# A change to a kernel

A Trainium2 kernel in raw Bass for eight cores. Each change is traced through the code before it is run; then its result is given, and at the end why.

## The inputs

From the reference program:

~~~python
D_MODEL = 1024
BATCH = 8
SEQ = 2048
DEPTH = 2
A_DILATION_PAIRS = ((128, 1), (512, 4), (2048, 16))
A_GROUPS = len(A_DILATION_PAIRS)
A_HEADS = 4
A_HEAD_DIM = 128
A_QK_WIDTH = A_GROUPS * A_HEADS * A_HEAD_DIM
A_OUT_WIDTH = A_HEADS * A_HEAD_DIM
A_BLOCK = 128
ROPE_THETA = 10000.0
NEG_INF = -1e30
B_WIDTH = 512
B_KERNEL = 31
C_WIDTH = D_MODEL
C_KERNEL = 3
FFN_HIDDEN = -(-8 * D_MODEL // (3 * 256)) * 256
PLE_DIM = 256
N_EVEN = (DEPTH + 1) // 2
N_ODD = DEPTH // 2
DN_ALPHA = float((2 * DEPTH) ** 0.25)
DN_BETA = float((8 * DEPTH) ** -0.25)
LN_EPS = 1e-5
EVEN_IN_WIDTH = 3 * A_QK_WIDTH + 2 * B_WIDTH
EVEN_OUT_WIDTH = A_OUT_WIDTH + B_WIDTH
kernel_name = "hybrid_dilated_attn_conformer_shortconv_deepnorm"
def setup_inputs(seed: int = 0) -> dict:
    key = jax.random.key(seed)
    ks = jax.random.split(key, 19)
    d = D_MODEL
    def nrm(k, shape, scale):
        return jax.random.normal(k, shape, jnp.float32) * scale
    return {
        "x": nrm(ks[0], (BATCH, SEQ, d), 1.0),
        "p": nrm(ks[1], (DEPTH, BATCH, SEQ, PLE_DIM), 1.0),
        "even_w_in": nrm(ks[2], (N_EVEN, d, EVEN_IN_WIDTH), d ** -0.5),
        "even_w_out": nrm(ks[3], (N_EVEN, EVEN_OUT_WIDTH, d), EVEN_OUT_WIDTH ** -0.5 * DN_BETA),
        "conf_conv_w": nrm(ks[4], (N_EVEN, B_KERNEL, B_WIDTH), B_KERNEL ** -0.5),
        "conf_conv_b": nrm(ks[5], (N_EVEN, B_WIDTH), 0.02),
        "conf_ln_g": 1.0 + nrm(ks[6], (N_EVEN, B_WIDTH), 0.02),
        "conf_ln_b": nrm(ks[7], (N_EVEN, B_WIDTH), 0.02),
        "odd_w_in": nrm(ks[8], (N_ODD, d, 3 * C_WIDTH), d ** -0.5),
        "odd_conv_w": nrm(ks[9], (N_ODD, C_KERNEL, C_WIDTH), C_KERNEL ** -0.5),
        "odd_w_out": nrm(ks[10], (N_ODD, C_WIDTH, d), C_WIDTH ** -0.5 * DN_BETA),
        "ln_mix_g": 1.0 + nrm(ks[11], (DEPTH, d), 0.02),
        "ln_mix_b": nrm(ks[12], (DEPTH, d), 0.02),
        "ln_ffn_g": 1.0 + nrm(ks[13], (DEPTH, d), 0.02),
        "ln_ffn_b": nrm(ks[14], (DEPTH, d), 0.02),
        "ffn_w_in": nrm(ks[15], (DEPTH, d, 2 * FFN_HIDDEN), d ** -0.5),
        "ffn_w_out": nrm(ks[16], (DEPTH, FFN_HIDDEN, d), FFN_HIDDEN ** -0.5 * DN_BETA),
        "ple_w_proj": nrm(ks[17], (DEPTH, PLE_DIM, d), PLE_DIM ** -0.5),
        "ple_w_gate": nrm(ks[18], (DEPTH, d, d), d ** -0.5),
    }
~~~

## The kernel

This version passes the check below. Parts that the changes do not touch are left out, as marked.

~~~python
import numpy as np
import concourse.bass as bass
import concourse.mybir as mybir
from concourse.bass_utils import run_bass_kernel_spmd
F32 = mybir.dt.float32
BF16 = mybir.dt.bfloat16
AF = mybir.ActivationFunctionType
ALU = mybir.AluOpType
T = 2048
D = 1024
NT = 16
FF = 2816
NF = 22
# ... lines 14 to 17 left out
K = 1024
BASE = 16512
R_A = BASE
R_B = R_A + 64 * K
R_C = R_B + 32 * K
# ... lines 23 to 25 left out
MISC = RING + 16 * K
FG = [(0, 4), (4, 8), (8, 12), (12, 16), (16, 22)]
UNITS = [(0, 0), (0, 2), (0, 1), (1, 2), (1, 1), (1, 0)]
PLACE = [0, 1, 2, 1, 2, 0]
# ... lines 30 to 112 left out
        kind = word.rstrip("0123456789.")
# ... lines 114 to 118 left out
def build():
    nc = bass.Bass("TRN2", target_bir_lowering=False)
    def din(name, shape):
        return nc.dram_tensor(name, list(shape), F32, kind="ExternalInput").ap()
# ... lines 123 to 137 left out
    lmb_d = din("ln_mix_b", [2, D])
    lfg_d = din("ln_ffn_g", [2, D])
    lfb_d = din("ln_ffn_b", [2, D])
    fwin_d = din("ffn_w_in", [2, NF, 128, 8, 256])
    fwout_d = din("ffn_w_out", [2, 128, NF, D])
    pwp_d = din("ple_w_proj", [2, 128, 2, D])
    pwg_d = din("ple_w_gate", [2, 128, 8, D])
    rope_d = din("rope", [4, 64, 2, 512])
# ... lines 146 to 151 stand in the diff
    def sb2(name, shape, dt, off, step):
        return [sb("%s%d" % (name, i), shape, dt, off + i * step) for i in range(2)]
    x_tok = sb("x_tok", [128, NT, D], F32, R_A)
# ... lines 155 to 160 left out
    xT = sb("xT", [128, 8, T], BF16, R_B)
# ... lines 162 to 196 left out
    ring = [sb("ring%d" % i, [128, 8, 256], BF16, RING + i * 4 * K) for i in range(4)]
    wqkv = ring + sb2("wx", [128, 8, 256], BF16, R_A + 32 * K, 4 * K)
    cursor = [MISC]
# ... lines 200 to 211 left out
    off_dg0 = cursor[0]
    sgt = [misc("sgt%d" % i, [128, 512], F32) for i in range(2)]
    ctmp = [misc("ctmp%d" % i, [128, 512], F32) for i in range(2)]
# ... lines 215 to 221 stand in the diff
    ccbB = sb("ccbB", [128, 512], F32, off_dg1)
    ext = sb2("ext", [128, 8, 256], BF16, off_dg1, 4 * K)
    L0b = sb("La3", [128, 256], F32, off_dg1)
# ... lines 225 to 231 stand in the diff
    L1 = [sb("Lb%d" % i, [128, 4, 2, 256], F32, R_A + o * K) for i, o in enumerate((8, 16, 40, 48))]
    cst = sb("cst", [128, 16, 6], F32, cursor[0] + 4 * K + 512)
# ... lines 234 to 239 stand in the diff
    mhalf, warm = mhalf2[:, 0:1], mhalf2[:, 1:2]
    ST = misc("ST", [128, 6, 16, 4], F32)
    assert cursor[0] <= 229376, cursor[0]
    PD = [nc.alloc_psum_tensor("pd%d" % i, [128, 1024], F32) for i in range(3)]
    PTB = [nc.alloc_psum_tensor("ptb%d" % i, [128, 1024], BF16) for i in range(2)]
    def half(i):
        return PD[i // 2][:, (i % 2) * 512:(i % 2) * 512 + 512]
    sem = nc.alloc_semaphore
# ... lines 248 to 270 left out
    d_wmix, d_lnp1, d_lnp1b, d_lnp2 = sem("d_wmix"), sem("d_lnp1"), sem("d_lnp1b"), sem("d_lnp2")
    pe_mo, dve_res, dve_mv1 = sem("pe_mo"), sem("dve_res"), sem("dve_mv1")
    pool_rs1, act_ln1 = sem("pool_rs1"), sem("act_ln1")
    dve_xg1, dve_aff1 = sem("dve_xg1"), sem("dve_aff1")
    act_cast1, pe_tr1, act_xT1 = sem("act_cast1"), sem("pe_tr1"), sem("act_xT1")
    d_wfo = [sem("d_wfo%d" % i) for i in range(2)]
    d_rx = [sem("d_rx%d" % i) for i in range(2)]
    d_ple = sem("d_ple")
# ... lines 279 to 284 stand in the diff
    pe_gate, act_sig, pe_proj, dve_sig = sem("pe_gate"), sem("act_sig"), sem("pe_proj"), sem("dve_sig")
    act_cast3, pe_tr3, act_xT3 = sem("act_cast3"), sem("pe_tr3"), sem("act_xT3")
    d_out = [sem("d_out%d" % i) for i in range(4)]
    dve_ub0, pe_ob, pe_oc, pe_oh = sem("dve_ub0"), sem("pe_ob"), sem("pe_oc"), sem("pe_oh")
    d_ext = [sem("d_ext%d" % i) for i in range(2)]
# ... lines 290 to 295 stand in the diff
    PE_ORDER, ACT_ORDER, DVE_ORDER, POOL_ORDER, SP_ORDER = orders()
    LEAD = [(u % 4, u // 4) for u in range(16)]
    AMID = {8: 0, 10: 1, 12: 2, 14: 3}
    def end_units(s):
        n = s - NT + 4
        return [n] if NT <= s < NT + 4 else []
    def layer_order(l):
# ... lines 303 to 315 left out
        for pi in range(4):
# ... lines 317 to 319 left out
        for c in range(5):
            q = c - 1
            if c < 4:
                for f in range(*FG[4]):
                    out.append(("in", f, c))
                    if q >= 0 and f >= 18:
                        out.append(("tr2", 4 * q + f - 18, 0))
                    if l == 0 and c >= 2 and f in (16, 20, 21):
                        out.append(("tr3", 4 * (q - 1) + {16: 1, 20: 2, 21: 3}[f], 0))
# ... lines 329 to 336 stand in the diff
                t = 4 * q + i
                if l == 1 and t == NT - 1:
# ... lines 339 to 353 stand in the diff
    TURNS = [[u for u in o if u[0][:2] != "tr"] for o in ORDER]
    SCORED = sum(k == "oc" or k == "in" for k, v in PE_ORDER[:PE_ORDER.index(("s", 47))])
    def pairs_of(turns, late, first):
        pairs, held = {}, [(first + i) % 3 for i in range(3)]
# ... lines 358 to 372 left out
        kind, a, b = u
# ... lines 374 to 386 left out
    def hidden_tile(l, f, tc):
        i = LEAD.index((f, tc)) if f < 4 else 16
        if i < 4:
            return pT[i // 2][:, i % 2, :]
        if l == 0 and i < 8:
# ... lines 392 to 399 stand in the diff
        l = int(k >= 28)
        return pe_fi, 88 * l + max(IN_NO[k - FK[l], tc] for tc in range(4)) + 1
    def h_done(l, pi, tc):
        return 88 * l + max(IN_NO[f, tc] for f in range(*FG[pi])) + 1
# ... lines 404 to 421 left out
        kind, v = BEFORE[u]
# ... lines 423 to 431 left out
    def tensor_program(pe):
# ... lines 433 to 645 left out
        def mixer_out(t, part):
# ... lines 647 to 659 left out
                                   rhs=WmixE[:, f, hf * 512:(hf + 1) * 512], start=(f == 4), stop=(f == 3))
            if part:
# ... lines 662 to 669 stand in the diff
            else:
                w_in = ringx[f - 20]
# ... lines 672 to 677 left out
        def norm_back(l, t):
            n = 16 * l + t
            pe.wait_ge(act_cast1, n + 1)
            if n == 0:
                pe.wait_ge(act_u, 48)
            else:
                pe.wait_ge(act_xT1, n)
            if l == 1 and t == 0:
                pe.wait_ge(act_xT3, 16)
            transpose_tile(castt[t % 2], 1, 8).then_inc(pe_tr1, 1)
        def odd_back(t):
            pe.wait_ge(act_cast3, t + 1)
            if t == 0:
                pe.wait_ge(act_xT1, 16)
            else:
                pe.wait_ge(act_xT3, t)
            transpose_tile(castd[t % 2], 1, 8).then_inc(pe_tr3, 1)
# ... lines 695 to 727 left out
        def odd_third(w, n, j, tc, bank):
# ... lines 729 to 738 left out
            for d in range(8):
                mm = pe.matmul(bank, lhsT=src[:, d, j2 * 128:(j2 + 1) * 128],
                               rhs=xT[:, d, tc * 512:(tc + 1) * 512], start=(d == 0), stop=(d == 7))
            return mm
        def layer_tail(l):
            o = 16 * l
            if l == 1:
                pe.wait_ge(d_wmix, 80)
# ... lines 747 to 755 stand in the diff
                elif kind == "mo":
                    t = a
                    if t % 4 == 0:
                        pe.wait_ge(dve_y, 29 + t // 4)
                    if t < 3:
                        pe.wait_ge(dve_u, (31, 32, 32)[t])
                        pe.wait_ge(dve_y, (29, 31, 32)[t])
# ... lines 763 to 770 left out
                elif kind == "out":
                    pi, t = a, b
                    nf = FG[pi][1] - FG[pi][0]
                    if t == 0:
                        pe.wait_ge(d_wfo[pi % 2], 16 * (3 * l + pi // 2 + 1))
# ... lines 776 to 780 left out
                    elif t % 4 == 0:
                        pe.wait_ge(dve_h, h_done(l, pi, t // 4))
                    turns = [(hf, ff) for hf in range(2) for ff in range(nf)]
                    if fresh:
                        turns = [(hf, ff) for hf in range(2) for ff in range(5)] + [(0, 5), (1, 5)]
# ... lines 786 to 792 stand in the diff
                    mm.then_inc(pe_fo, 1)
                elif kind == "gate":
                    t = a
# ... lines 796 to 802 stand in the diff
                                           rhs=Wpg[:, c, hf * 512:(hf + 1) * 512], start=(c == 0), stop=(c == 7))
                        if l == 1 and t == NT - 1:
                            mm.then_inc(pe_gate, 1)
                    if l == 0 or t < NT - 1:
                        mm.then_inc(pe_gate, 1)
# ... lines 808 to 823 left out
                elif kind == "odb":
                    j, tc = a, b
                    odd_third(2, OD_NO[j, tc], j, tc, bank[:, 0:512]).then_inc(pe_ob, 1)
        def short_conv_rest():
            for n in range(8, 32):
                j, tc = divmod(n, 4)
                if n == 8:
                    pe.wait_ge(dve_y, 7)
# ... lines 832 to 834 left out
                if n == 9:
                    pe.wait_ge(dve_y, 8)
# ... lines 837 to 839 left out
                else:
                    pe.wait_ge(dve_y, max(n - 1, 8))
                odd_third(2, n, j, tc, odd_half(n, 2)).then_inc(pe_ob, 1)
# ... lines 843 to 852 left out
    def scalar_program(act):
        def v_move(n, i):
# ... lines 855 to 859 left out
            act.activation(out=Vb[n % 2][:, 2 * i:2 * i + 2, :], in_=bank.rearrange("p (b n) -> p b n", b=2),
                           func=AF.Copy).then_inc(act_v, 1)
        def load_first(c):
            act.dma_start(out=wf[0][:, 4 * c:4 * c + 4], in_=ewin_d[0, 0, :, 4 * c:4 * c + 4, :]).then_inc(d_wf[c], 16)
        def round_x(c):
            q, i = divmod(c, 4)
            act.wait_ge(d_xf[q % 2][i], 16 * (q // 2 + 1))
            act.activation(out=xT[:, 2 * i:2 * i + 2, q * 512:(q + 1) * 512], in_=xf[q % 2][:, 2 * i:2 * i + 2, :],
                           func=AF.Copy).then_inc(act_cx, 1)
# ... lines 869 to 888 left out
        def store_statistics(u):
# ... lines 890 to 894 left out
            dst, src = scs[hp][PLACE[u] - 1], ST[:, u]
            if g == 1:
                dst = dst.rearrange("(n p r) f -> p n (r f)", p=128, r=4)
                src = src.rearrange("p (n r) f -> p n (r f)", r=4)
            else:
                dst = dst.rearrange("(p r) f -> p (r f)", p=128)
# ... lines 901 to 954 left out
        def even_mixer():
# ... lines 956 to 962 left out
            act.activation(out=wqkv[2][:, 0:4], in_=wf[1][:, 0:4], func=AF.Copy).then_inc(act_cw, 1)
            for kind, v in ACT_ORDER:
# ... lines 965 to 968 left out
                elif kind == "rc":
                    cs = slice(v * 512, (v + 1) * 512)
                    act.wait_ge(*d_rope[v])
                    act.activation(out=rcs[64:128, :, cs], in_=rcs[0:64, :, cs], func=AF.Copy).then_inc(act_rc, 1)
                elif kind == "wg":
                    act.wait_ge(d_xf[0][v], 48)
                    act.activation(out=Wglu[:, 2 * v:2 * v + 2, 0:512], in_=xf[0][:, 2 * v:2 * v + 2, :],
                                   func=AF.Copy).then_inc(act_cg, 1)
# ... lines 977 to 1008 left out
        def squares(l, t):
# ... lines 1010 to 1013 left out
            act.activation(out=xT[:, :, t * 128:(t + 1) * 128], in_=x_tok[:, t, :].rearrange("p (c n) -> p c n", c=8),
                           func=AF.Square, bias=mv[:, t, 3:4], accum_out=mv[:, t, 1:2]).then_inc(act_ln1, 1)
        def cast1(l, t):
            n = 16 * l + t
            act.wait_ge(dve_aff1, n + 1)
# ... lines 1019 to 1029 stand in the diff
            act.activation(out=xT[:, :, t * 128:(t + 1) * 128], in_=PTB[1][:].rearrange("p (c n) -> p c n", c=8),
                           func=AF.Copy).then_inc(act_xT3, 1)
        def norm_slot(s):
# ... lines 1033 to 1040 stand in the diff
            for n in end_units(s):
                silu(1, *LEAD[n])
        def cast2(l, t):
            n, dst = 16 * l + t, gate_tile(l, t)
            act.wait_ge(dve_aff2, n + 1)
            if l == 0 and t >= 12:
# ... lines 1047 to 1060 stand in the diff
            if t >= 2:
                act.wait_ge(pe_tr3, t - 1)
            act.activation(out=castd[t % 2][:], in_=x_tok[:, t, :], func=AF.Copy).then_inc(act_cast3, 1)
        def odd_copy(n, bank):
# ... lines 1065 to 1067 left out
            act.activation(out=sgt[n % 2][:], in_=bank, func=AF.Copy).then_inc(act_oc, 1)
        def sigmoid(l, t):
            act.wait_ge(pe_gate, 16 * l + t + 1)
            if t >= 2:
                act.wait_ge(dve_x3, 16 * l + t - 1)
            if l == 1 and t == NT - 1:
                for hf in range(2):
                    act.wait_ge(pe_gate, 32 + hf)
# ... lines 1076 to 1080 left out
        def odd_early(j2, tc):
            odd_copy(OD_NO[j2, tc], PD[PAIR[0]["od", j2, tc]][:, 0:512])
        def embedding(l):
            for c in range(5):
                q = c - 1
                if c < 4:
                    for f in range(*FG[4]):
                        if l == 0 and q >= 1:
                            if f in (18, 19):
                                cast3(4 * (q - 1) + f - 16)
                            if f in (16, 17):
                                xT3_move(4 * (q - 1) + f - 16)
                        silu(l, f, c)
                        if q >= 0 and 17 <= f < 21:
                            cast2(l, 4 * q + f - 17)
                        if l == 0 and q >= 1 and f >= 20:
# ... lines 1097 to 1130 stand in the diff
        even_mixer()
        for l in range(2):
            if l == 1:
                for s in range(NT + 8):
# ... lines 1135 to 1144 left out
    def vector_program(dve):
        def rope(n, i, part):
# ... lines 1147 to 1157 left out
            if part == 0:
                dve.tensor_tensor(out=rt2[:, 1, :], in0=bank, in1=rcs[:, 1, cs], op=ALU.mult).then_inc(dve_rope, 1)
            else:
                dve.scalar_tensor_tensor(out=rt2[:, 0, :], in0=bank, scalar=-1.0, in1=rcs[:, 1, cs], op0=ALU.mult,
                                         op1=ALU.mult).then_inc(dve_rope, 1)
# ... lines 1163 to 1276 left out
        def round_weights(c):
            dve.wait_ge(d_wf[c], 16)
            src = (wf[0][:, 0:4], wf[0][:, 4:8], wfk[0][:], wfk[1][:], wf[1][:, 0:4], wf[1][:, 4:8])[c]
            dst = wqkv[c // 2][:, c % 2 * 4:c % 2 * 4 + 4]
# ... lines 1281 to 1344 left out
        def affine1(l, t):
            n, xt = 16 * l + t, x_tok[:, t, :]
            if t == 0:
                dve.wait_ge(d_lnp1, 16 * (l + 1))
                dve.wait_ge(d_lnp1b, 16 * (l + 1))
            dve.wait_ge(act_ln1, n + 1)
            dve.scalar_tensor_tensor(out=xt, in0=xt, scalar=mv[:, t, 3:4], in1=lnp1g[l][:], op0=ALU.add,
# ... lines 1352 to 1358 stand in the diff
            dve.wait_ge(dve_mv2, 16 * l + t + 1)
            dve.scalar_tensor_tensor(out=xt, in0=xt, scalar=mv[:, t, 0:1], in1=lnp2[:, 0, :], op0=ALU.subtract,
                                     op1=ALU.mult).then_inc(dve_xg2, 1)
        def shift2(l, t):
            xt = x_tok[:, t, :]
# ... lines 1364 to 1367 left out
        def hidden(l, f, tc):
            n = 88 * l + IN_NO[f, tc]
            pi = next(i for i, (f0, f1) in enumerate(FG) if f0 <= f < f1)
            dve.wait_ge(act_silu, n + 1)
            ht = hidden_tile(l, f, tc)
            if pi == 4 and f == 16:
                dve.wait_ge(pe_fo, 80 * l + 64 + 4 * tc)
            elif pi > 0 and f == FG[pi][0]:
                dve.wait_ge(pe_fo, 80 * l + 16 * (pi - 1) + 4 * tc + 4)
# ... lines 1377 to 1380 left out
            dve.tensor_tensor(out=ht, in0=PD[PAIR[l]["in", f, tc]][:, 512:1024], in1=sgt[n % 2][:],
                              op=ALU.mult).then_inc(dve_h, 1)
        def accumulate(l, pi, t):
            n = 80 * l + 16 * pi + t
            xt = x_tok[:, t, :]
            bank = PD[PAIR[l]["out", pi, t]]
            dve.wait_ge(pe_fo, n + 1)
            if pi == 0:
                dve.wait_ge(dve_aff1, 16 * l + t + 1)
                dve.wait_ge(act_cast1, 16 * l + t + 1)
                dve.scalar_tensor_tensor(out=xt, in0=xt, scalar=ALPHA, in1=bank[:], op0=ALU.mult,
                                         op1=ALU.add).then_inc(dve_acc, 1)
            else:
                dve.wait_ge(dve_acc, n - 15)
                dve.tensor_tensor(out=xt, in0=xt, in1=bank[:], op=ALU.add).then_inc(dve_acc, 1)
        def residual(l, t):
            n = 16 * l + t
            xt = x_tok[:, t, :]
# ... lines 1399 to 1401 left out
            dve.scalar_tensor_tensor(out=xt, in0=xt, scalar=ALPHA, in1=PD[PAIR[l]["mo", t, 0]][:], op0=ALU.mult, op1=ALU.add,
                                     accum_out=mv[:, t, 0:1]).then_inc(dve_res, 1)
            dve.wait_ge(dve_res, n + 1)
            dve.tensor_scalar_mul(out=mv[:, t, 3:4], in0=mv[:, t, 0:1], scalar1=-1.0 / D).then_inc(dve_mv1, 1)
        def norm_slot(s):
            if s - 1 in AMID:
                hidden(1, *LEAD[AMID[s - 1]])
            if s < NT:
# ... lines 1410 to 1415 stand in the diff
            n = 16 * l + t
            dve.wait_ge(pe_proj, n + 1)
            parts = [slice(0, 512), slice(512, D)] if n == 31 else [slice(0, D)]
            for k, sl in enumerate(parts):
                dve.wait_ge(act_sig, n + 1 + k)
                dve.tensor_tensor(out=sigt[t % 2][:, sl], in0=PD[PAIR[l]["proj", t, 0]][:, sl], in1=sigt[t % 2][:, sl],
                                  op=ALU.mult).then_inc(dve_sig, 1)
                dve.wait_ge(dve_sig, n + 1 + k)
                dve.tensor_tensor(out=x_tok[:, t, sl], in0=x_tok[:, t, sl], in1=sigt[t % 2][:, sl],
                                  op=ALU.add).then_inc(dve_x3, 1)
        def odd_unit(n, j, tc, bank_h, bank_b):
# ... lines 1427 to 1430 left out
            dve.tensor_tensor(out=u[:, 2 + a:514 + a], in0=bank_h, in1=sgt[n % 2][:], op=ALU.mult).then_inc(dve_u, 1)
# ... lines 1432 to 1434 left out
            dve.scalar_tensor_tensor(out=ct[:], in0=u[:, 1 + a:513 + a], scalar=ocw[:, j, 1:2], in1=ct[:],
                                     op0=ALU.mult, op1=ALU.add).then_inc(dve_ct, 1)
            dve.wait_ge(dve_ct, 3 * n + 2)
            dve.scalar_tensor_tensor(out=ct[:], in0=u[:, a:512 + a], scalar=ocw[:, j, 0:1], in1=ct[:],
                                     op0=ALU.mult, op1=ALU.add).then_inc(dve_ct, 1)
            dve.wait_ge(dve_ct, 3 * n + 3)
            dve.wait_ge(pe_ob, n + 1)
# ... lines 1442 to 1455 stand in the diff
            dve.wait_ge(d_lnp2, 32 * (l + 1))
            for c in range(5):
                q = c - 1
                if c < 4:
                    for f in range(*FG[4]):
# ... lines 1461 to 1463 left out
                        if q >= 0 and f >= 20:
                            turn(l, 4 * q + f - 20)
                    for i in range(4):
                        a = 4 * c + i
                        accumulate(l, 4, a)
# ... lines 1469 to 1474 stand in the diff
                    for i in range(2):
                        dve.memset(ube[i][:, 0:2], 0.0).then_inc(dve_ub0, 1)
                    dve.wait_ge(dve_ub0, 2)
                    odd_early(0, 0)
                    turn(0, 12)
                    odd_early(1, 0)
                    turn(0, 13)
# ... lines 1482 to 1489 stand in the diff
                    if 0 < c < 4:
# ... lines 1491 to 1500 left out
        for l in range(2):
# ... lines 1502 to 1512 left out
            if l == 0:
                dve.wait_ge(dve_x3, 16)
# ... lines 1515 to 1519 left out
    def gpsimd_program(pool):
        def load_piece(k):
            if k >= 4:
# ... lines 1523 to 1528 stand in the diff
        def load_unit(n, w):
# ... lines 1530 to 1547 left out
        def expand(c, h):
# ... lines 1549 to 1552 left out
            pool.tensor_tensor(out=Wt[1][:, 4 * h:4 * h + 4].rearrange("p g s (a c) -> p (g s a) c", c=8),
                               in0=base[:, 192 * h:192 * h + 192].unsqueeze(2).broadcast_to([128, 192, 8]),
                               in1=dlt[:].unsqueeze(1).broadcast_to([128, 192, 8]), op=ALU.mult).then_inc(pool_wt, 1)
# ... lines 1556 to 1562 left out
        def scales(tiles, ready, value, eps, done, n):
# ... lines 1564 to 1566 left out
            pool.tensor_scalar(out=m, in0=mv[:, tiles, 0], scalar1=-1.0, scalar2=None, op0=ALU.mult).then_inc(pool_ve, 1)
            pool.wait_ge(pool_ve, len(scaled) + 1)
            scaled.append(n)
            pool.tensor_tensor(out=r, in0=r, in1=mhalf[:].broadcast_to([128, k]), op=ALU.pow).then_inc(done, 1)
            pool.wait_ge(done, 2 * n + 1)
            pool.tensor_tensor(out=m, in0=m, in1=r, op=ALU.mult).then_inc(done, 1)
# ... lines 1573 to 1585 left out
        def load_wmix():
            pool.wait_ge(pe_proj, 16)
            pool.wait_ge(dve_y, 8)
            pool.dma_start(out=Wmix[:], in_=owout_d).then_inc(d_wmix, 16)
        def load_wfo(l, pi):
# ... lines 1591 to 1593 left out
            else:
                pool.wait_ge(pe_fo, 80 * l + 16 * (pi - 1))
            n = min(f1 - f0, 4)
            pool.dma_start(out=Wfo[pi % 2][:, 0:n, :],
                           in_=fwout_d[l][:, f0:f0 + n, :]).then_inc(d_wfo[pi % 2], 16)
# ... lines 1599 to 1629 left out
        for kind, v in POOL_ORDER:
# ... lines 1631 to 1691 left out
    def sync_program(sp):
# ... lines 1693 to 1715 left out
        for dst, src in ((clg, clg_d), (clb, clb_d), (ocw, ocw_d)):
            sp.dma_start(out=dst[:], in_=src).then_inc(d_prm, 16)
        sp.dma_start(out=ccbB[:], in_=ccb_d.broadcast_to([128, 512])).then_inc(d_prm, 16)
# ... lines 1719 to 1735 left out
        def load_rows(m):
            hp, t = divmod(m, 16)
            rows = slice(t * 128, (t + 1) * 128)
# ... lines 1739 to 1755 left out
            if t % 3 == 2:
                sp.dma_start(out=L0a[:], in_=scr[0][rows, 0:2, :]).then_inc(d_l0[2], 16)
                sp.dma_start(out=L0b[:], in_=scr[0][rows, 2, :]).then_inc(d_l0[2], 16)
            else:
                sp.dma_start(out=L0[t % 3][:], in_=scr[0][rows]).then_inc(d_l0[t % 3], 16)
        def load_x(t):
# ... lines 1762 to 1772 left out
            else:
                sp.wait_ge(pe_u, 48)
# ... lines 1775 to 1785 stand in the diff
        def store(t):
            sp.wait_ge(dve_x3, 16 + t + 1)
            if t >= 4:
                sp.wait_ge(d_out[t % 4], 16 * (t // 4))
            sp.dma_start(out=out_d[t * 128:(t + 1) * 128, :], in_=x_tok[:, t, :]).then_inc(d_out[t % 4], 16)
        for kind, v in SP_ORDER:
# ... lines 1792 to 1799 left out
            elif kind == "lp":
                if v == 0:
                    for i in range(2):
                        sp.wait_ge(d_u[i], 32 * len(range(i, 40, 3)))
# ... lines 1804 to 1815 stand in the diff
                    sp.dma_start(out=lnp2[:, 0, :], in_=lfg_d[l:l + 1, :].broadcast_to([128, D])).then_inc(d_lnp2, 16)
# ... lines 1817 to 1822 stand in the diff
        for hf in range(2):
            sl = slice(hf * 512, (hf + 1) * 512)
            sp.wait_ge(dve_x3, 32 + hf)
            sp.dma_start(out=out_d[1920:2048, sl], in_=x_tok[:, 15, sl]).then_inc(d_out[3], 16)
# ... lines 1827 to 1836 left out
def _rope_tables():
    half = 64
    inv = 10000.0 ** (-np.arange(half, dtype=np.float64) / half)
    pos = np.arange(T, dtype=np.float64)
    ang = pos[:, None] * inv[None, :]
    c = np.cos(ang).T.astype(np.float32)
# ... lines 1843 to 1848 stand in the diff
    k, n = w.shape[0] // 128, w.shape[1]
    if cols is None:
        return np.ascontiguousarray(w.reshape(k, 128, n).transpose(1, 0, 2))
    return np.ascontiguousarray(w.reshape(k, 128, n // cols, cols).transpose(2, 1, 0, 3))
# ... lines 1853 to 1865 left out
def make_in_maps(inputs):
# ... lines 1867 to 1870 left out
    fw = f(inputs["ffn_w_in"]).reshape(2, D, 2, NF, 128).transpose(0, 1, 3, 2, 4).reshape(2, D, 2 * FF)
    rows, wide = _conv_rows(f(inputs["conf_conv_w"])[0])
    shared = {
# ... lines 1874 to 1880 left out
        "conf_ln_b": np.ascontiguousarray(f(inputs["conf_ln_b"]).reshape(4, 128).T),
        "odd_w_in": np.ascontiguousarray(ow[[1, 2, 0]].transpose(1, 0, 2, 3, 4).reshape(12, 128, 8, 256)),
        "odd_conv_w": np.ascontiguousarray(f(inputs["odd_conv_w"])[0].reshape(3, 8, 128).transpose(2, 1, 0)),
        "odd_w_out": _blocked(f(inputs["odd_w_out"])[0]),
        "ln_mix_g": f(inputs["ln_mix_g"]),
# ... lines 1886 to 1892 stand in the diff
        "rope": _rope_tables(),
# ... lines 1894 to 1912 left out
~~~

## The check

Each version is built for the chip and then run in the instruction-level simulator with its race detector on. The run must end, and the outputs must be finite and agree with the reference within bounds. A version can fail by a data race, a semaphore race, a deadlock, NaN or inf, wrong values, a read of memory that it has not written, or a refusal by the build. The simulator fills memory that was never written with NaN and refuses most reads of bytes that still belong to an earlier tile.

## Change 1, to the kernel above

~~~diff
--- before.py
+++ after.py
@@ -146,6 +146,7 @@
     out_d = nc.dram_tensor("out", [T, D], F32, kind="ExternalOutput").ap()
     scr = [nc.dram_tensor("scr%d" % hp, [T, 3 - hp, 256], F32, kind="Internal").ap() for hp in range(2)]
     xs = nc.dram_tensor("xs", [32, 128, D], BF16, kind="Internal").ap()
+    xp = nc.dram_tensor("xp", [8, 128, 2 * D], BF16, kind="Internal").ap()
     scs = [nc.dram_tensor("scs%d" % hp, [2, T, 4], F32, kind="Internal").ap() for hp in range(2)]
     def sb(name, shape, dt, off):
         return nc.alloc_sbuf_tensor_at(name, list(shape), dt, offset=off)
@@ -215,7 +216,9 @@
     off_dg1 = cursor[0]
     castt = [misc("castt%d" % i, [128, D], BF16) for i in range(2)]
     castg = castt + [sb("castg%d" % i, [128, D], BF16, off_dg0 + (4 + 2 * i) * K) for i in range(2)]
+    pairb = [sb("pairb0", [128, 2 * D], BF16, off_dg1), sb("pairb1", [128, 2 * D], BF16, R_C + 44 * K)]
     x2T = [misc("x2T%d" % i, [128, 8, 128], BF16) for i in range(2)]
+    x2Tc = sb("x2Tc", [128, 8, 128], BF16, R_C + 6 * K)
     dlt32 = sb("dlt32", [128, 8], F32, off_dg0)
     Pb = sb2("Pb", [128, 1024], BF16, off_dg0, 2 * K)
     sS = [sb("sS0", [128, 4, 256], F32, off_dg0 + 4 * K), sb("sS1", [128, 4, 256], F32, off_dg1 + 4 * K)]
@@ -225,7 +228,7 @@
     pT = [misc("pT%d" % i, [128, 2, 512], BF16) for i in range(2)]
     PTt = sb2("PTt", [128, 1024], BF16, cursor[0] - 4 * K, 2 * K)
     lnp1g = [sb("lnp1g0", [128, D], F32, cursor[0]), sb("lnp1g1", [128, D], F32, off_dg1 + 4 * K)]
-    lnp1b = sb("lnp1b", [128, D], F32, off_dg0 + 4 * K)
+    lnp1b = [sb("lnp1b0", [128, D], F32, off_dg0 + 4 * K), sb("lnp1b1", [128, D], F32, cursor[0])]
     Ust = sb2("Ust", [128, 2, 256], F32, cursor[0], 2 * K) + [sb("Ust2", [128, 2, 256], F32, off_dg1 + 2 * K)]
     ao = [ao0] + [sb("ao%d" % i, [128, 256], BF16, cursor[0] + 4 * K + (0, 992, 1504)[i - 1]) for i in (1, 2, 3)]
     wfk = [sb("wfk%d" % i, [128, 4, 256], F32, o + 4 * K) for i, o in enumerate((off_dg0, off_dg1))]
@@ -234,6 +237,7 @@
     mden = sb("mden", [128, NT, 3, 2], F32, cursor[0] + 4 * K + 512)
     sigt = [misc("sigt0", [128, D], F32), sigt1]
     castd = [sb("castd0", [128, D], BF16, R_C + 48 * K), misc("castd1", [128, D], BF16)]
+    x2Td = [sb("x2Td0", [128, 8, 128], BF16, R_C + 48 * K), sb("x2Td1", [128, 8, 128], BF16, cursor[0] - 2 * K)]
     stt = [misc("stt%d" % i, [128, 2, 6], F32) for i in range(2)]
     mv = misc("mv", [128, NT, 4], F32)
     mhalf2 = misc("mhalf", [128, 2], F32)
@@ -279,6 +283,7 @@
     pe_fi, act_silu, dve_h = sem("pe_fi"), sem("act_silu"), sem("dve_h")
     pe_fo, dve_acc, dve_bn2, dve_mv2 = sem("pe_fo"), sem("dve_acc"), sem("dve_bn2"), sem("dve_mv2")
     pool_rs2, dve_xg2, dve_aff2, dve_x3 = sem("pool_rs2"), sem("dve_xg2"), sem("dve_aff2"), sem("dve_x3")
+    dve_xT1 = sem("dve_xT1")
     act_cast2, dve_x2T = sem("act_cast2"), sem("dve_x2T")
     d_xs, d_xb = ([sem("d_%s%d" % (n, i)) for i in range(2)] for n in ("xs", "xb"))
     d_p = [sem("d_p%d" % i) for i in range(2)]
@@ -290,6 +295,7 @@
     act_oc, dve_u, dve_ct, dve_y = sem("act_oc"), sem("dve_u"), sem("dve_ct"), sem("dve_y")
     pieces = [fwin_d[0][f] for f in range(NF - 2)]
     ODD_RING = {0: 20, 1: 21, 2: 22, 3: 23, 6: 24, 7: 25, 8: 26, 9: 27}
+    ODD_AT = len(pieces)
     pieces += [owin_d[o] for o in ODD_RING] + [fwin_d[1][f] for f in range(NF - 2)]
     FK = (0, 28)
     landed = [16 * (k // 4 + 1) for k in range(len(pieces))]
@@ -329,8 +335,8 @@
                 for i in range(4):
                     out.append(("out", 4, 4 * c + i))
             elif l == 0:
-                out += [("tr3", 9, 0), ("od", 0, 0), ("odb", 0, 0), ("tr3", 10, 0), ("tr2", 12, 0), ("od", 1, 0), ("odb", 1, 0),
-                        ("tr3", 11, 0), ("tr2", 13, 0)]
+                out += [("od", 0, 0), ("odb", 0, 0), ("tr3", 9, 0), ("tr2", 12, 0), ("od", 1, 0), ("odb", 1, 0),
+                        ("tr3", 10, 0), ("tr2", 13, 0)]
             if q < 0:
                 continue
             for i in range(4):
@@ -339,15 +345,19 @@
                     out += [("proj", t, 0), ("gate", t, 0)]
                     continue
                 out.append(("gate", t, 0))
-                if c == 4 and i < 2 or l == 1 and c == 3 and i >= 2:
+                if l == 0 and c == 4 and i < 2:
                     out.append(("tr2", t + 2, 0))
+                if l == 1 and c == 3:
+                    out.append(("tr2", t + 4, 0))
                 out.append(("proj", t, 0))
                 if l == 0 and i == 3:
                     out.append(("tr3", 4 * q, 0))
                 if l == 0 and c == 4 and i < 2:
                     out += [("od", i, 1), ("odb", i, 1)]
+                    if i == 0:
+                        out.append(("tr3", 11, 0))
         if l == 0:
-            out += [("od", 0, 2), ("odb", 0, 2), ("tr3", 13, 0), ("od", 1, 2), ("odb", 1, 2), ("tr3", 14, 0), ("tr3", 15, 0),
+            out += [("od", 0, 2), ("tr3", 13, 0), ("odb", 0, 2), ("tr3", 14, 0), ("od", 1, 2), ("tr3", 15, 0), ("odb", 1, 2),
                     ("od", 0, 3), ("odb", 0, 3), ("od", 1, 3), ("odb", 1, 3)]
         return out
     ORDER = [layer_order(0), layer_order(1)]
@@ -392,8 +402,20 @@
             return x2T[i // 2 - 2][:, 4 * (i % 2):4 * (i % 2) + 4, :].rearrange("p c n -> p (c n)")
         pi = next(i for i, (f0, f1) in enumerate(FG) if f0 <= f < f1)
         return hTf[:, f - FG[pi][0], tc * 512:(tc + 1) * 512] if pi < 4 else hTq[:, f - 16, :]
+    def turned_tile(l, t):
+        if l:
+            return (x2T + x2Td)[t % 4]
+        return (x2T + [x2Tc])[t % 3] if t < 12 else x2T[t % 2]
     def gate_tile(l, t):
         return castg[t % 2 if l == 0 and t >= 12 else t % 4]
+    def token_columns(l, t):
+        if l == 0:
+            return slice(t % 4 * 128, (t % 4 + 1) * 128)
+        first = t % 4 // 2 * 256 + t % 2
+        return slice(first, first + 255, 2)
+    def pair_columns(t):
+        first = t // 2 * 256 + t % 2
+        return slice(first, first + 255, 2)
     def piece_used(k):
         if 20 <= k < 28:
             return pe_ob, 32 if k == 27 else 24 if k >= 24 else 16 if k == 23 else 8
@@ -662,8 +684,12 @@
                 mm.then_inc(pe_mo, 1)
         def ffn_in(l, f, tc):
             bank = turn_bank(l, ("in", f, tc))
-            if f < 4:
-                pe.wait_ge(act_xT1, 16 * l + 4 * tc + 4)
+            if f < 4 and l == 0:
+                pe.wait_ge(act_xT1, 4 * tc + 4)
+            elif f < 4 and tc == 0:
+                pe.wait_ge(act_xT1, 20)
+            elif f < 4:
+                pe.wait_ge(dve_xT1, 2 * tc)
             if f < 20:
                 w_in = ring[(FK[l] + f) % 4]
                 pe.wait_ge(d_ring[(FK[l] + f) % 4], landed[FK[l] + f])
@@ -747,9 +773,9 @@
             for kind, a, b in ORDER[l][32 * (1 - l):]:
                 if kind[:2] != "tr" and kind != "in":
                     bank = turn_bank(l, (kind, a, b))
-                if kind == "tr1":
+                if kind == "tr1" and a < 4:
                     norm_back(1, a)
-                elif kind == "tr2":
+                elif kind in ("tr1", "tr2"):
                     continue
                 elif kind == "tr3":
                     odd_back(a)
@@ -786,7 +812,7 @@
                     for hf, ff in turns:
                         if fresh and (hf, ff) == (0, 5):
                             pe.wait_ge(dve_h, h_done(l, pi, t // 4))
-                        ht = hidden_tile(l, FG[pi][0] + ff, t // 4)[:, t % 4 * 128:(t % 4 + 1) * 128]
+                        ht = hidden_tile(l, FG[pi][0] + ff, t // 4)[:, token_columns(l, t)]
                         wo = Wfo[pi % 2][:, ff, :] if pi < 4 else Wfo[ff // 4][:, ff % 4, :]
                         mm = pe.matmul(bank[:, hf * 512:(hf + 1) * 512], lhsT=ht, rhs=wo[:, hf * 512:(hf + 1) * 512],
                                        start=(ff == 0), stop=(ff == nf - 1))
@@ -796,7 +822,7 @@
                     if t == 0:
                         pe.wait_ge(d_ple, 32 * (l + 1))
                     pe.wait_ge(dve_x2T, o + t + 1)
-                    pairs = x2T[t % 2][:].rearrange("p c n -> p (c n)").rearrange("p (c n w) -> p c n w", c=4, w=2)
+                    pairs = turned_tile(l, t)[:].rearrange("p c n -> p (c n)").rearrange("p (c n w) -> p c n w", c=4, w=2)
                     for hf in range(2):
                         for c in range(8):
                             mm = pe.matmul(bank[:, hf * 512:(hf + 1) * 512], lhsT=pairs[:, c // 2, :, c % 2],
@@ -1019,11 +1045,29 @@
             if t >= 2:
                 act.wait_ge(pe_tr1, n - 1)
             elif l:
-                act.wait_ge(dve_x2T, 15 + t)
-            act.activation(out=castt[t % 2][:], in_=x_tok[:, t, :], func=AF.Copy).then_inc(act_cast1, 1)
+                act.wait_ge(dve_x2T, 16)
+            dst = castt[t % 2][:]
+            act.activation(out=dst.rearrange("p (c q j) -> p q c j", c=8, q=4) if l else dst,
+                           in_=x_tok[:, t, :].rearrange("p (q c j) -> p q c j", c=8, q=4) if l else x_tok[:, t, :],
+                           func=AF.Copy).then_inc(act_cast1, 1)
+        def cast_pair(t):
+            k, w = divmod(t, 2)
+            act.wait_ge(dve_aff1, 16 + t + 1)
+            if k >= 4:
+                act.wait_ge(dve_xT1, k - 3)
+            elif k == 3:
+                act.wait_ge(dve_y, 32)
+            else:
+                act.wait_ge(pe_tr1, 20)
+            act.activation(out=pairb[k % 2][:].rearrange("p (d w) -> p d w", w=2)[:, :, w], in_=x_tok[:, t, :],
+                           func=AF.Copy).then_inc(act_cast1, 1)
+            if w:
+                act.wait_ge(act_cast1, 16 + t + 1)
+                act.dma_start(out=xp[k], in_=pairb[k % 2][:]).then_inc(d_xs[k % 2], 16)
         def xT_move(l, t):
             act.wait_ge(pe_tr1, 16 * l + t + 1)
-            act.activation(out=xT[:, :, t * 128:(t + 1) * 128], in_=PTB[1][:].rearrange("p (c n) -> p c n", c=8),
+            cols = pair_columns(t) if l else slice(t * 128, (t + 1) * 128)
+            act.activation(out=xT[:, :, cols], in_=PTB[1][:].rearrange("p (c n) -> p c n", c=8),
                            func=AF.Copy).then_inc(act_xT1, 1)
         def xT3_move(t):
             act.wait_ge(pe_tr3, t + 1)
@@ -1033,8 +1077,11 @@
             if s - 1 in AMID:
                 silu(1, *LEAD[AMID[s - 1]])
             if 0 <= s - 2 < NT:
-                cast1(1, s - 2)
-            if 0 <= s - 3 < NT:
+                if s < 6:
+                    cast1(1, s - 2)
+                else:
+                    cast_pair(s - 2)
+            if 0 <= s - 3 < 4:
                 xT_move(1, s - 3)
             if s < NT:
                 squares(1, s)
@@ -1047,14 +1094,16 @@
                 act.wait_ge(dve_x2T, t - 1)
             elif t >= 4:
                 act.wait_ge(dve_x2T, n - 3)
+            elif l and t < 2:
+                act.wait_ge(dve_xT1, 5)
             elif t < 2:
-                act.wait_ge(pe_tr1, 16 * l + 15 + t)
+                act.wait_ge(pe_tr1, 15 + t)
             else:
                 act.wait_ge(dve_aff1, 16 * l + 16)
             act.activation(out=dst[:], in_=x_tok[:, t, :], func=AF.Copy).then_inc(act_cast2, 1)
             act.wait_ge(act_cast2, n + 1)
             if n >= 2:
-                act.wait_ge(d_xs[t % 2], 16 * (n // 2))
+                act.wait_ge(d_xs[t % 2], 16 * (n // 2 + 3 * l))
             act.dma_start(out=xs[n], in_=dst[:]).then_inc(d_xs[t % 2], 16)
         def cast3(t):
             act.wait_ge(dve_x3, t + 1)
@@ -1097,34 +1146,36 @@
                             xT3_move(4 * (q - 1) + f - 18)
                 elif l == 0:
                     xT3_move(8)
-                    xT3_move(9)
+                    cast2(l, 12)
                     cast3(10)
                     odd_early(0, 0)
+                    cast2(l, 13)
+                    xT3_move(9)
                     cast3(11)
-                    cast2(l, 12)
+                    odd_early(1, 0)
                     xT3_move(10)
-                    odd_early(1, 0)
-                    cast2(l, 13)
-                    xT3_move(11)
                 for i in range(4):
                     t = 4 * q + i
                     if q >= 0:
-                        ahead = c == 4 and i < 2 or l == 1 and c == 3 and i >= 2
-                        if ahead:
+                        if l == 0 and c == 4 and i < 2:
                             cast2(l, t + 2)
                         sigmoid(l, t)
+                        if l == 1 and c == 3:
+                            cast2(l, t + 4)
                         if l == 0 and i >= 2:
                             cast3(t - 2)
                         if l == 0 and c == 4 and i < 2:
                             odd_early(i, 1)
+                            if i == 0:
+                                xT3_move(11)
             if l == 0:
                 xT3_move(12)
                 cast3(14)
                 odd_early(0, 2)
                 xT3_move(13)
                 cast3(15)
+                xT3_move(14)
                 odd_early(1, 2)
-                xT3_move(14)
                 xT3_move(15)
                 odd_early(0, 3)
                 odd_early(1, 3)
@@ -1352,7 +1403,7 @@
                                      op1=ALU.mult).then_inc(dve_xg1, 1)
             dve.wait_ge(pool_rs1, n + 1)
             dve.wait_ge(dve_xg1, n + 1)
-            dve.scalar_tensor_tensor(out=xt, in0=xt, scalar=mv[:, t, 2:3], in1=lnp1b[:], op0=ALU.mult,
+            dve.scalar_tensor_tensor(out=xt, in0=xt, scalar=mv[:, t, 2:3], in1=lnp1b[l][:], op0=ALU.mult,
                                      op1=ALU.add).then_inc(dve_aff1, 1)
         def gain2(l, t):
             xt = x_tok[:, t, :]
@@ -1410,6 +1461,8 @@
                 residual(1, s)
             if 0 < s <= NT:
                 affine1(1, s - 1)
+            if s >= 9 and s % 2 and s < 21:
+                turn_pair((s - 5) // 2)
             for n in end_units(s):
                 hidden(1, *LEAD[n])
         def sig_mult(l, t):
@@ -1442,14 +1495,22 @@
             dve.tensor_tensor(out=yT[:, j, tc * 512:(tc + 1) * 512], in0=bank_b, in1=ct[:], op=ALU.mult).then_inc(dve_y, 1)
         def odd_early(j2, tc):
             odd_unit(OD_NO[j2, tc], j2, tc, PD[PAIR[0]["od", j2, tc]][:, 512:1024], PD[PAIR[0]["odb", j2, tc]][:, 0:512])
+        def turn_pair(k):
+            dve.wait_ge(d_xb[k % 2], 64 * (8 + k // 2))
+            dve.transpose(out=xT[:].bitcast(F32)[:, :, k * 128:(k + 1) * 128].rearrange("p c (a i) -> p a c i", a=4),
+                          in_=pairb[k % 2][:].bitcast(F32).rearrange("p (a c j) -> p a c j", a=4, c=8)).then_inc(dve_xT1, 1)
         def turn(l, t):
             n = 16 * l + t
-            dve.wait_ge(d_xb[t % 2], 64 * (n // 2 + 1))
-            if n >= 2:
-                dve.wait_ge(pe_gate, n - 1)
-            else:
-                dve.wait_ge(pe_fo, 16)
-            dve.transpose(out=x2T[t % 2][:].bitcast(F32).rearrange("p c n -> p (c n)").rearrange("p (c a i) -> p a c i", c=4, a=4),
+            dve.wait_ge(d_xb[t % 2], 64 * (n // 2 + 1 + 3 * l))
+            if l:
+                dve.wait_ge(pe_gate, max(n - 3, 16))
+                if t < 4:
+                    dve.wait_ge(pe_tr3, 16)
+            elif t < 3:
+                dve.wait_ge(pe_fo, 64)
+            else:
+                dve.wait_ge(pe_gate, t - 2 if t < 14 else t - 1)
+            dve.transpose(out=turned_tile(l, t)[:].bitcast(F32).rearrange("p c n -> p (c n)").rearrange("p (c a i) -> p a c i", c=4, a=4),
                           in_=gate_tile(l, t)[:].bitcast(F32).rearrange("p (a c j) -> p a c j", a=4, c=4)).then_inc(dve_x2T, 1)
         def embedding(l):
             o = 16 * l
@@ -1469,6 +1530,10 @@
                         statistics(a, dve_acc, 80 * l + 64 + a + 1).then_inc(dve_bn2, 1)
                         dve.wait_ge(dve_bn2, o + a + 1)
                         dve.bn_aggr(out=mv[:, a, 0:2], in_=stt[a % 2][:]).then_inc(dve_mv2, 1)
+                    if q >= 0:
+                        turn(l, 4 * q + 2)
+                        if l == 1:
+                            turn(l, 4 * q + 3)
                     for i in range(4 if c == 0 else 2):
                         gain2(l, 4 * c + i)
                 elif l == 0:
@@ -1482,8 +1547,10 @@
                 for i in range(4):
                     t = 4 * q + i
                     if q >= 0:
+                        if l == 0 and c < 4 and i == 0:
+                            turn(l, t + 3)
                         sig_mult(l, t)
-                        if i < 2 or l == 1 and c == 3:
+                        if c == 4 and i < 2 or l == 1 and c == 3 and i >= 2:
                             turn(l, t + 2)
                         if l == 0 and c == 4 and i < 2:
                             odd_early(i, 1)
@@ -1523,6 +1590,8 @@
                 s, v = piece_used(k - 4)
                 pool.wait_ge(s, v)
                 pool.wait_ge(d_ring[k % 4], landed[k - 4])
+                if k == ODD_AT:
+                    pool.wait_ge(dve_x2T, 10)
             else:
                 pool.wait_ge(pe_q, 96)
             pool.dma_start(out=ring[k % 4][:], in_=pieces[k]).then_inc(d_ring[k % 4], 16)
@@ -1775,11 +1844,16 @@
             if t >= 8:
                 sp.wait_ge(d_x[t % 8], 16)
             sp.dma_start(out=x_tok[:, t, :], in_=x_d[t * 128:(t + 1) * 128, :]).then_inc(d_x[t % 8], 16)
+        def back_pair(k):
+            sp.wait_ge(d_xs[k % 2], 16 * (8 + k // 2))
+            for q in range(4):
+                sp.dma_start(out=pairb[k % 2][32 * q:32 * q + 32, :].rearrange("p (a e) -> p a e", a=4),
+                             in_=xp[k][:, 512 * q:512 * q + 512].rearrange("(a i) e -> i a e", a=4)).then_inc(d_xb[k % 2], 16)
         def back(l, t):
             n = 16 * l + t
-            sp.wait_ge(d_xs[t % 2], 16 * (n // 2 + 1))
+            sp.wait_ge(d_xs[t % 2], 16 * (n // 2 + 1 + 3 * l))
             if n >= 2:
-                sp.wait_ge(d_xb[t % 2], 64 * (n // 2))
+                sp.wait_ge(d_xb[t % 2], 64 * (n // 2 + 3 * l))
             for q in range(4):
                 sp.dma_start(out=gate_tile(l, t)[32 * q:32 * q + 32, :].rearrange("p (a e) -> p a e", a=4),
                              in_=xs[n][:, 256 * q:256 * q + 256].rearrange("(a i) e -> i a e", a=4)).then_inc(d_xb[t % 2], 16)
@@ -1804,12 +1878,12 @@
                     sp.dma_start(out=lnp1g[0][:], in_=lmg_d[0:1, :].broadcast_to([128, D])).then_inc(d_lnp1, 16)
                 else:
                     sp.wait_ge(act_exp, 188)
-                    sp.dma_start(out=lnp1b[:], in_=lmb_d[0:1, :].broadcast_to([128, D])).then_inc(d_lnp1b, 16)
+                    sp.dma_start(out=lnp1b[0][:], in_=lmb_d[0:1, :].broadcast_to([128, D])).then_inc(d_lnp1b, 16)
         for l in range(2):
             if l == 1:
-                sp.wait_ge(dve_y, 32)
+                sp.wait_ge(dve_x3, 16)
                 sp.dma_start(out=lnp1g[1][:], in_=lmg_d[1:2, :].broadcast_to([128, D])).then_inc(d_lnp1, 16)
-                sp.dma_start(out=lnp1b[:], in_=lmb_d[1:2, :].broadcast_to([128, D])).then_inc(d_lnp1b, 16)
+                sp.dma_start(out=lnp1b[1][:], in_=lmb_d[1:2, :].broadcast_to([128, D])).then_inc(d_lnp1b, 16)
             for kind, a, b in ORDER[l][32 * (1 - l):]:
                 if (kind, a, b) == ("out", 0, 0):
                     sp.wait_ge(pe_mo, 16 * (l + 1))
@@ -1817,6 +1891,8 @@
                     sp.dma_start(out=lnp2[:, 1, :], in_=lfb_d[l:l + 1, :].broadcast_to([128, D])).then_inc(d_lnp2, 16)
                 elif kind == "tr2":
                     back(l, a)
+                elif kind == "tr1" and a % 2 and a >= 4:
+                    back_pair(a // 2)
                 elif kind == "proj" and l == 1 and a >= 2:
                     store(a - 2)
         store(14)
@@ -1843,6 +1919,11 @@
     s = np.sin(ang).T.astype(np.float32)
     both = np.stack([c, s], axis=1)
     return np.ascontiguousarray(both.reshape(64, 2, 4, 512).transpose(2, 0, 1, 3))
+def _turned(w, cols=None):
+    rows = w.reshape(4, 8, 32, -1).transpose(0, 2, 1, 3).reshape(128, 8, -1)
+    if cols is None:
+        return np.ascontiguousarray(rows)
+    return np.ascontiguousarray(rows.reshape(128, 8, -1, cols).transpose(2, 0, 1, 3))
 def _paired(w):
     return np.ascontiguousarray(w.reshape(4, 4, 32, 2, -1).transpose(0, 2, 1, 3, 4).reshape(128, 8, -1))
 def _blocked(w, cols=None):
@@ -1886,7 +1967,7 @@
         "ln_mix_b": f(inputs["ln_mix_b"]),
         "ln_ffn_g": f(inputs["ln_ffn_g"]),
         "ln_ffn_b": f(inputs["ln_ffn_b"]),
-        "ffn_w_in": np.stack([_blocked(w, 256) for w in fw]),
+        "ffn_w_in": np.stack([_blocked(fw[0], 256), _turned(fw[1], 256)]),
         "ffn_w_out": np.stack([_blocked(w) for w in f(inputs["ffn_w_out"])]),
         "ple_w_proj": np.stack([_blocked(w) for w in f(inputs["ple_w_proj"])]),
         "ple_w_gate": np.stack([_paired(w) for w in f(inputs["ple_w_gate"])]),
~~~

### Trace

**Step 1. The diff in order.**
- DRAM scratch `xp` [8,128,2048] bf16.
- SBUF views `pairb0` (off_dg1), `pairb1` (R_C+44K), 4 KiB each, and `x2Tc` (R_C+6K).
- `lnp1b` becomes two tiles; `lnp1b1` sits at `cursor[0]`.
- `x2Td0` (R_C+48K) and `x2Td1` (`cursor[0]-2K`); semaphore `dve_xT1`; constant `ODD_AT` = 20.
- `layer_order`: tr3 and tr2 are moved, and layer 1 tr2(t+4) goes into c=3.
- Helpers `turned_tile`, `token_columns`, `pair_columns`.
- PE: `ffn_in` waits; tr1 with a≥4 skipped; out columns; gate source.
- ACT: `cast1` permuted; `cast_pair`; `xT_move` columns; `cast2` waits; `embedding` order.
- DVE: `lnp1b[l]`, `turn_pair`, `turn` waits and places.
- Pool: wait at piece 20. SP: `back_pair`, d_xs/d_xb counts, lnp1 wait `dve_x3` 16.
- Host: `_turned` for `fw[1]`.

**Step 2. Is the pair layout consistent?** `pairb` holds element 2d+w, so one 32-bit word is feature d of tiles 2k and 2k+1. `back_pair` puts into partition 32q+i, block a, the 512 bf16 from 512q of row 32a+i. That is features 256q..256q+255 of token 32a+i. The transpose reads (a c j) with c=8, j=32 and writes partition 32q+j, chunk c, word 128k+32a+i. Feature 256q+32c+j thus lands at partition 32q+j, chunk c. The bf16 column is 256k+2·token+w, which is `pair_columns`. `_turned` reshapes rows to (4,8,32) and orders (0,2,1): partition 32q+j, chunk c. These match. Both transpose sides are [128,4,8,32] fp32 in SBUF, built of 32×32 blocks, the unit the Trainium skill gives under "VectorE: DVE Perf Modes".

**Step 3. Tiles 0 to 3.** `cast1` sends (q c j) to (c q j), so position 128c+32q+j holds feature 256q+32c+j. The PE transpose of chunk c gives partition 32q+j. The layout agrees with step 2.

**Step 4. Output side.** For t=5, `token_columns` gives first=1, columns 1,3..255. For t=7 it is 257..511. Each has 128 columns and picks tile 2k+w. The accumulation lands in the right `x_tok` tile.

**Step 5. Do squares clobber xT?** `squares` writes columns of tile t as scratch. `xT_move(1,0)` at slot 3 now writes columns 0..254, which cover scratch of tile 1. In slot 3 `cast1(1,1)` comes first and waits `dve_aff1` 18, which needs `act_ln1` 18, so that square has completed. For tile 2 at slot 5, `cast1(1,3)` plays the same part. `turn_pair(k)` at s=2k+5 follows `affine1(2k+1)`, which waited on its square.

**Step 6. Counts.** s=9,11..19 gives k=2..7, so `dve_xT1` ends at 6. `ffn_in` waits 2, 4, 6 for tc=1, 2, 3; pairs 2,3 are tc=1. Layer 0 leaves each d_xs at 128. Pair 2 makes it 144 = 16·(8+1), pair 6 makes 176, and pair 7 makes 176 on the other one. `cast2` for n=16 waits 16·(8+3)=176. d_xb: 512, then 576 for pair 2, 704 after pair 6; `back` n=16 waits 704 and `turn` waits 768. Pair 4 is stored only after `dve_xT1` ≥ 1, so no two increments of one semaphore compete.

**Step 7. Reuse of pairb.** k=2 waits `pe_tr1` 20, when PE has read both castt tiles. k=4 waits 1 (pair 2 turned), k=7 waits 4 (pair 5 turned). `back_pair` overwrites the tile only after the store's full d_xs count. `cast2(1,0)` and `(1,1)` reuse pairb0 after `dve_xT1` 5, that is pair 6.

**Step 8. Can the norm slots lock?** Tile 5 is cast at ACT slot 7 and needs DVE slot 6. `turn_pair(2)` is DVE slot 9. ACT slot 10 casts tile 8 and waits on that turn; DVE slot 9 needs only ACT up to slot 9. Middle: k=5, tile 10 at slot 12, waits count 2 from DVE slot 11. Last: tile 14 at slot 16 waits 4 from DVE slot 15, and the turn of pair 7 at 19 needs ACT slot 17. No cycle. DVE's loop bound is left out, but `end_units` has work at s=19.

**Step 9. Layer 0 turns.** Slots are t%3 to t=11, then t%2. t=3 waits `pe_gate` 1 (tile 0). t=12 takes x2T[0], last used by 9, and waits 10. t=13 follows 10 and waits 11. t=14 follows 12 and waits 13. t=15 waits 14. t<3 waits `pe_fo` 64, after all outs of groups 0..3 that read the lead hidden tiles. Turn 3 comes before `sig_mult(0)`, but gate 0 needs only turn 0. Are all made once? DVE has 4q, 4q+1 at f=20, 21, then 4q+2, 4q+3; 12, 13 in the `elif`; 14, 15 at c=4. Complete.

**Step 10. Layer 1 turns.** Four slots, wait n-3, which is the gate of tile t-4. `pe_tr3` 16 frees castd under x2Td. Tiles 12 and 13 turn at c=3, i=2,3; 14 and 15 at c=4. ACT casts 12..15 after sigmoids 8..11. The DVE lines that place `shift2` of 12..15 are partly left out, so it is not shown that each precedes the next `sig_mult`. SP issues back(14) before store(8), and no printed wait of another engine depends on that store.

**Step 11. tr3 order.** The PE sequence is 0..8, then 9, 10, 11, 12..15. ACT moves come in the same order. `cast3(11)` waits `pe_tr3` 10, PE has tr3 9 right after odb(0,0), and ACT's `odd_early(0,0)` is before it. tr3 10 needs move 9, issued before `cast3(11)`. Closed.

**Step 12. Early lnp1 loads.** `lnp1g1` covers x2T; `dve_x3` 16 implies all sixteen gates. `lnp1b1` covers sigt0 by the printed misc order, and the same count ends its last reader, tile 14. Layer 1 hidden leads do not take the x2T branch. `sigmoid(1,0)` needs a turn issued after all affines.

**Step 13. Pool.** Piece 20 already had to wait for the last use of f=16 at c=3. Turn 9 happens at f=21 of c=3 and needs pieces up to 19 only. The added wait, 10, is reachable, unless a needed Pool job stands behind it in the omitted order.

**Step 14. R_C+44K.** The waits before pairb1 are `dve_y` 32, and it stays live until pair 7 turns at s=19, past `pe_mo` 32. Whether lnp2, Wmix, Wfo or Wpg covers those bytes stands in omitted lines. The same holds for x2Tc at R_C+6K, whose `pe_fo` 64 wait suits the hidden-tile area.

**Step 15. Weighing.** Every printed layout, count and reuse closes. The riskiest access is the DVE write of pairs into xT beside ACT's scratch squares; `affine1`'s `dve.wait_ge(act_ln1, n + 1)` closes it. Left over are the unseen neighbours of pairb1, where a data race would be the first failure, and unseen `shift2` order, where it would be a deadlock. The forecast is a pass.

Verdict before the run: it passes the check (chance of passing: 77 in 100).

### Result

The version failed with a data race.

~~~text
RaceCondition: Single-core race (core 0)
WRITE(lnp1g1_144) without proper synchronization with prior op WRITE(ext1_137) that updates d_ext1 to 16, but this WRITE only waited on d_ext1 >= 0. Both are SDMA packets (numbered per (queue, engine) ring, over the whole run, in the order their producers registered them): prior is packets on SWDGE queue 0 (qPoolDynamic) engines 0,1,2,3,4,5,6,7,8,9,10,11,12,13,14,15 (#66 on engine 0); current is packets on HWDGE queue of SP (qSPDynamicHW) engines 0,1,2,3,4,5,6,7,8,9,10,11,12,13,14,15 (#230 on engine 0): different DMA queues, and nothing but a waited semaphore orders packets across queues. Reme [cut]
Prior Instruction I-17328 :  PL DMACopy out=[dt.bfloat16@ext1_137_set:[[2048, 128], [1, 2048]]] in=[dt.float32@odd_w_in_set+1310720:[[2048, 128], [1, 2048]]] queue=qPoolDynamic mode=Copy oob_is_err=True cce_op=AluOpType.bypass single_packet=False ant_dge_precooked=False  update:S[d_ext1]+=16
Current Instruction I-17978 :  SP DMACopy out=[dt.float32@lnp1g1_144_set:[[1024, 128], [1, 1024]]] in=[dt.float32@ln_mix_g_set+1024:[[0, 128], [1, 1024]]] queue=qSPDynamicHW mode=Copy oob_is_err=True cce_op=AluOpType.bypass single_packet=False ant_dge_precooked=True  update:S[d_lnp1]+=16
~~~

## Trying a fix

The message, which is cut after `Reme`, sets two DMA writes against each other. The prior one is Pool's load of `ext1`, adding 16 to `d_ext1`; the current one is SP's load of `lnp1g1`, which waited on `d_ext1` >= 0. `ext1` is at `off_dg1` plus 4K, and so is `lnp1g1`. Step 12 saw only `x2T` there. The Pool load carries `odd_w_in` for the short convolution, so it may land, and PE may read it, after all layer 0 gates. The change put `sp.wait_ge(dve_x3, 16)` where `sp.wait_ge(dve_y, 32)` stood, and that count covers neither. A repair must order SP behind the last projection unit. `dve_y` 32 does: each unit waits `pe_ob` before its product. Ahead of both loads it also covers `lnp1b1`, should later short-convolution buffers share its bytes.

~~~diff
--- before.py
+++ after.py
@@ -1882,5 +1882,5 @@
         for l in range(2):
             if l == 1:
-                sp.wait_ge(dve_x3, 16)
+                sp.wait_ge(dve_y, 32)
                 sp.dma_start(out=lnp1g[1][:], in_=lmg_d[1:2, :].broadcast_to([128, D])).then_inc(d_lnp1, 16)
                 sp.dma_start(out=lnp1b[1][:], in_=lmb_d[1:2, :].broadcast_to([128, D])).then_inc(d_lnp1b, 16)
~~~

`dve_y` 32 comes after PE's last odd unit, hence after the `ext1` load and its reads. DVE waits `dve_x3` 16 before those units, so `sigt0` under `lnp1b1` is free too. No layer 0 work needs these loads, so no cycle arises, and no count or space changes. Left over are faults the first one hid: neighbours of `pairb1` and `x2Tc` in left-out lines, and the order of the layer 1 turns. A pass is somewhat likelier than not. Chance of passing: 72 in 100.

The patched version passed the check.

The run confirms the cause on SP's side: with `dve_y` 32 restored the check passes, though the patched version was not run on a chip. It cures the race, but also holds back the `lnp1b[1]` load, giving up all of the change's early loading. That part rests on supposed buffers in left-out lines. "DVE waits `dve_x3` 16 before those units" is false for the eight `odd_early` units, which precede that wait.

## Why change 1 failed

The Trainium skill's page "DMA: Bandwidth & Descriptors" gives the rule: nothing orders DMAs across queues but a completion semaphore that is waited for. Before the change `sp.wait_ge(dve_y, 32)` supplied that order through DVE and PE. A chip can be harmed too: gains can overwrite weights still needed by `short_conv_rest`, or a late weight load can overwrite the gains (not run).

The trace in hindsight. Step 12 went wrong by omission: "`lnp1g1` covers x2T; `dve_x3` 16 implies all sixteen gates". Both halves are true, but the step took x2T for the only tenant of those bytes that mattered. The printed line `ext = sb2("ext", [128, 8, 256], BF16, off_dg1, 4 * K)` gives another.

`ODD_RING` omits pieces 4, 5, 10 and 11, which points to the `ext` tiles, and `short_conv_rest` runs to n=31. Step 1 lists only the new wait; what the removed one had guarded was never listed.

Step 15's "Every printed layout, count and reuse closes" is therefore false. Its leftover suspicions, the neighbours of `pairb1` and the order of `shift2`, were not the fault; the patched version keeps those lines unchanged.

To carry over. When a wait before a load is replaced by an earlier one, list every buffer view that overlaps the destination bytes, and check the new count against the last write and last read of each, not only the most obvious tenant.
